# A change to a kernel

A Trainium2 kernel in raw Bass. Each change is traced through the code before it is run; then its result is given, and at the end why.

## The inputs

From the reference program:

~~~python
D_MODEL = 1024
BATCH = 1
SEQ = 1024
DEPTH = 1
HEAD_DIM = 64
D_A = D_MODEL // 4
D_B = 3 * D_MODEL // 8
D_C = 3 * D_MODEL // 8
D_MIX = D_A + D_B + D_C
N_HEADS_A = D_A // HEAD_DIM
N_BLOCKS_B = D_B // HEAD_DIM
N_HEADS_C = D_C // HEAD_DIM
CHUNK = 128
CONV_B = 4
LRU_C = 8.0
LORA_W = 64
LORA_A = 64
LORA_G = 128
D_FF = 2816
CONV_FF = 3
N_MOD = 6
EPS = 1e-6
LN_EPS = 1e-5
GN_EPS = 64e-5
P_A = 2 * D_A
P_B = 2 * D_B
P_C = 3 * D_C + LORA_W + LORA_A + LORA_G
P_IN = P_A + P_B + P_C
_first_inputs = first_inputs
_narrow_inputs = first_inputs
CHUNK_2 = 64
D_MIX_2 = D_MODEL
S5_WIDTH = D_MIX_2 // 2
S5_GROUP = 16
S5_GROUPS = S5_WIDTH // S5_GROUP
S5_STATE = 64
S5_DT_MIN = 0.001
S5_DT_MAX = 0.1
RET_WIDTH = D_MIX_2 - S5_WIDTH
RET_HEADS = 4
RET_DV = RET_WIDTH // RET_HEADS
RET_DK = RET_DV // 2
D_IN = S5_WIDTH + 2 * RET_HEADS * RET_DK + 2 * RET_WIDTH
CONV_W = 3
ROPE_BASE = 10000.0
DEEPNORM_ALPHA = (2.0 * DEPTH) ** 0.25
DEEPNORM_BETA = (8.0 * DEPTH) ** -0.25
def setup_inputs(seed=0):
    out = dict(first_inputs(seed))
    for name, value in second_inputs(seed + 1).items():
        if name != "x":
            out[name + "_2"] = value
    return out
def setup_inputs(seed=0):
    import zlib
    import numpy as np
    out = dict(_drawn_inputs(seed))
    spreads = {}
    factors = {'rwkv_k_k': 2.694, 's5_lambda_re_2': 3.237, 's5_glu_b_2': 8.0, 's5_out_gain_2': 4.303}
    for name, (base, spread) in spreads.items():
        noise = np.random.default_rng([zlib.crc32(name.encode()), seed]).standard_normal(out[name].shape)
        drawn = base * np.exp(spread * noise) if base else spread * noise
        out[name] = __import__('jax').numpy.asarray(drawn.astype(out[name].dtype))
    for name, factor in factors.items():
        out[name] = (out[name] * factor).astype(out[name].dtype)
    return out
~~~

## The kernel

This version passes the check below. Parts that the changes do not touch are left out, as marked.

~~~python
from contextlib import ExitStack
import numpy as np
import concourse.bass as bass
from concourse import mybir
F32 = mybir.dt.float32
BF16 = mybir.dt.bfloat16
F32R = mybir.dt.float32r
I32 = mybir.dt.int32
ALU = mybir.AluOpType
ACT = mybir.ActivationFunctionType
P = 128
D = 1024
S = 1024
# ... lines 14 to 22 left out
CH = 128
NC = S // CH
S5_T = 8
S5_G = 32
S5_N = S // S5_T
# ... lines 28 to 43 left out
for _name, _n in [("ident", 128), ("ones", 128), ("block_ones", 128), ("block_mean", 128), ("causal", 128),
# ... lines 45 to 51 left out
def shape_constants():
    c = np.zeros((P, NCONST), np.float32)
    def put(name, a):
        at, n = CONST[name]
# ... lines 56 to 58 left out
    put("ident", r == k)
# ... lines 60 to 63 left out
    m1 = (r64 % 2 == 1) & (k64 == r64 - 1)
    m1t = (r64 % 2 == 0) & (k64 == r64 + 1)
# ... lines 66 to 70 left out
    heads = np.arange(4, dtype=np.float64)
    lg = np.log1p(-(2.0 ** (-5.0 - heads)))
    same = (r // 64) == (k // 64)
    decay = (np.concatenate([np.where(same, np.exp(np.abs(r - k) * g), 0.0) * 64.0 ** -0.5 for g in lg], 1))
    tcol = np.arange(P)
    xi = np.concatenate([np.exp(((tcol % 64)[None, :] + 1.0) * lg[2 * i + tcol // 64][:, None]) for i in range(2)], 1)
    ret = np.concatenate([decay, xi], 1).astype(np.float32)
    put("ret_zeta", np.stack([np.where(tcol // 64 == j, np.exp((63.0 - (tcol % 64)) * x) * 64.0 ** -0.5, 0.0)
                              for j in range(2) for x in lg], 1))
    put("head0", (r < 64))
    put("head1", (r >= 64))
# ... lines 82 to 88 stand in the diff
    cos, sin = np.cos(ang), np.sin(ang)
    rope = np.stack([np.concatenate([cos] * 4, 0), np.concatenate([-sin, sin] * 2, 0)], 1).astype(np.float32)
    n_row = np.broadcast_to(np.arange(S5_N, dtype=np.float32), (P, S5_N)).copy()
    return {"const": c, "keep": keep, "ret": ret, "rope": rope, "n_row": n_row}
def build(nc, a):
    with ExitStack() as ctx:
        sems, counts = {}, {}
        def E(name):
            if name not in sems:
                sems[name] = ctx.enter_context(nc.semaphore(name))
            return sems[name]
        def sb(name, shape, dt=F32):
            return ctx.enter_context(nc.sbuf_tensor(name, shape, dt))
        with nc.sbuf_tensor("work", [P, 47, S], F32) as W:
            pass
        HR0 = sb("rounded_0_7", [P, 8, S], F32R)
        HR = sb("rhs_rounded", [P, 8, S], F32R)
        HH = sb("hidden_rounded", [P, 11, S], F32R)
        M27 = sb("slots_27_41", [P, 15, S])
        WR = sb("weights_rounded", [P, 3, S], F32R)
        M45 = sb("slots_45_46", [P, 2, S])
        slot_47 = sb("slot_47", [P, S])
        par = sb("par", [P, NVEC])
# ... lines 112 to 118 stand in the diff
        lru_w = W[:, LRUW, 0:768].rearrange("p (g i n) -> p g i n", g=2, i=3)
        PT = [ctx.enter_context(nc.psum_tensor(f"pt{i}", [P, S], F32)) for i in range(4)]
        def w(slot):
            if slot >= 48:
                return EX[:, slot - 48, :]
            return W[:, slot, :] if slot < 47 else slot_47[:, :]
        def col(name, i=0, n=1):
            return par[:, COL[name] + i:COL[name] + i + n]
        def const(name):
            at, n = CONST[name]
            return cst[:, at:at + n]
        def small(at, n=1):
            return sm[:, at:at + n]
        def bank(b):
            return PT[b // 2][:, (b % 2) * 512:(b % 2) * 512 + 512]
# ... lines 134 to 137 left out
        RR, KK, VV, XWA, XG = 21, 24, 27, 30, 31
        Z, B, GG, BV = 0, 3, (6, 7, 32), (33, 34, 37)
# ... lines 140 to 142 left out
        CA, CB_, CC, CD = (8, 9, 10), (11, 12, 13), (14, 15, 38), (39, 40, 41)
# ... lines 144 to 154 left out
        def pt(name):
            return PT[place[name] % 4]
# ... lines 157 to 168 left out
        BESIDE = (("c1", "c4", "c7"), ("c2", "c5", "c8"), ("o0", "o1", "o2"))
        for i in range(3):
            first, second, third = BESIDE[i]
# ... lines 172 to 174 left out
            use(first, "dve")
            use(f"kks{i}", "dve")
            use(f"kkb{i}", "dve")
            use(second, "dve")
            use(f"bon{i}", "dve")
            use(third, "dve")
        for step, later in (("gm", (3,)), ("gv", (4, 5)), ("gb", (6, 7))):
            for i in range(3):
                use(f"{step}{i}", "dve")
# ... lines 184 to 190 left out
        S5_STEPS = {"A": (("br", "act"), ("brs", "act"), ("tp", "dve")), "B": (("xs", "dve"), ("xx", "dve")), "C": (("yy", "act"),)}
        ORDER2 = ["u0", "u1", "u2", "u3", "q0", "q1", ("swap", 0), ("A", 0), ("B", 0), "k0", ("swap", 1), ("C", 0), "k1",
                  ("swap", 2), ("A", 1), ("B", 1), "V0", ("swap", 3), ("C", 1), "g0", ("A", 2), ("B", 2), "V1", ("C", 2), "g1",
                  ("A", 3), ("B", 3), "g2", ("C", 3), "g3"]
# ... lines 195 to 203 left out
        job2 = {nm: n for n, (nm, _) in enumerate(JOBS2)}
# ... lines 205 to 231 left out
        def did(eng, ins, name):
            counts[name] = counts.get(name, 0) + 1
            ins.then_inc(E(name), 1)
            eng.wait_ge(E(name), counts[name])
            return counts[name]
# ... lines 237 to 248 left out
        job1 = {nm: n for n, (nm, _) in enumerate(JOBS1)}
# ... lines 250 to 253 left out
        def p1_lo(n):
            return M45[:, :, :].rearrange("p a n -> p (a n)").bitcast(BF16)[:, (n % 3) * S:(n % 3) * S + S]
# ... lines 256 to 259 left out
        def lo(slot, i):
            return w(slot + i // 2).bitcast(BF16)[:, (i % 2) * S:(i % 2) * S + S]
# ... lines 262 to 278 left out
        def row_sums(pe, name, src, counts):
            claim(pe, name)
            for k, s in enumerate(src):
                pe.wait_ge(E("squares"), counts[k])
                for h in range(2):
                    ins = pe.matmul(pt(name)[0:1, h * 512:h * 512 + 512], const("ones")[:, 0:1],
                                    w(s)[:, h * 512:h * 512 + 512], start=(k == 0), stop=(k == 7), skip_group_check=True)
            ins.then_inc(E("pt_filled"), 1)
        def row_kept(act, name):
            filled(act, name)
            emptied(act, act.activation(w(ROW)[0:1, :], pt(name)[0:1, :], ACT.Copy), name, "act")
        def row_columns(pe, name, row):
            claim(pe, name)
            pe.wait_ge(E("pt_emptied_act"), ordinal[row])
            for st in range(8):
                ins = pe.matmul(pt(name)[:, st:st + 1], w(ROW)[0:1, st * P:(st + 1) * P], const("ones")[0:1, 0:1],
                                start=True, stop=True, skip_group_check=True)
            ins.then_inc(E("pt_filled"), 1)
        def token_rows(pe, name, ready, rows):
            claim(pe, name)
            pe.wait_ge(E(ready[0]), ready[1])
            for st in range(8):
                ins = pe.matmul(pt(name)[:, st * P:(st + 1) * P], rows(st), const("ident"), start=True, stop=True,
                                skip_group_check=True)
            ins.then_inc(E("pt_filled"), 1)
        def one_row(st):
            return small(RS + st).to_broadcast([P, P])
        def head_rows(pe, name, ready, at):
            claim(pe, name)
            pe.wait_ge(E(ready[0]), ready[1])
            for st in range(8):
                for h in range(2):
                    ins = pe.matmul(pt(name)[h * HD:(h + 1) * HD, st * P:(st + 1) * P],
                                    small(at + 2 * st + h).to_broadcast([P, HD]), const("ident"), start=True, stop=True,
# ... lines 313 to 327 left out
        def linear(pe, name, weights, rhs_slots, wait=None, ready=None):
# ... lines 329 to 332 left out
            for h in range(2):
                for k, s in enumerate(rhs_slots):
# ... lines 335 to 338 left out
            ins.then_inc(E("pt_filled"), 1)
        def bank_a(i):
            return PT[i][:, 0:512]
        def bank_b(i):
            return PT[i][:, 512:1024]
        def half(n):
            return slice(64 * n, 64 * n + 64)
# ... lines 346 to 368 stand in the diff
        def wv(i):
            return w(CB_[i])[:, 384:640]
        def zu(i):
            return w(CB_[i])[:, 640:896]
        def rbuf(i):
            return w(CB_[i])[:, 896:1024]
        def seqmaj(i, n, h):
            return w(CC[i])[:, n * P + h * 64:n * P + h * 64 + 64]
        def z_and_mv(i, h, rows):
            return W[rows, CC[i]:CD[i] + 1:CD[i] - CC[i], h * 64:h * 64 + 64]
        def gbuf(i):
            return w(CC[i])[:, 512:576]
        def s_scaled(i):
            return w(CC[i])[:, 576:640]
        def state(i):
            return w(CC[i])[:, 640:704]
        def s_ended(i):
            return w(CC[i])[:, 704:768]
        def both(base, i, step, tt):
            return W[:, base + i:base + i + step + 1:step, tt]
        def core_pool(pool):
            pool.wait_ge(E("pt_filled"), place["c8"] + 1)
            for s in CA + CC:
                did(pool, pool.memset(w(s), 0.0), "core_zeroed")
            def units(c):
                for i in range(3):
                    if c > 1:
                        pool.wait_ge(E("solve_done"), 9 * (c - 2) + 6 + i + 1)
                    did(pool, pool.tensor_copy(inverse(c, i).rearrange("p (x n) -> p x n", x=4),
                                               const("unit").unsqueeze(1).to_broadcast([P, 4, 64])), "inverse_unit")
            units(0)
            pool.wait_ge(E("p_end"), 3)
            for c in range(NC):
                if c < NC - 1:
                    units(c + 1)
                for i in range(3):
                    if c > 0:
                        pool.wait_ge(E("state_new"), 3 * (c - 1) + i + 1)
                    did(pool, pool.tensor_scalar(s_scaled(i), state(i), small(PMID + 8 * i + c), None, ALU.mult), "pool_step")
                    did(pool, pool.tensor_scalar(s_ended(i), s_scaled(i), small(PEND + 8 * i + c), None, ALU.mult),
                        "state_scaled")
        def core_act(act):
# ... lines 411 to 432 stand in the diff
                did(act, act.activation(W[:, CD[0]:CD[2] + 1, 0:P], bank(6)[:, 0:384].rearrange("p (i n) -> p i n", i=3),
                                        ACT.Copy), "mv_kept")
                for i in range(3):
                    act.wait_ge(E("solve_done"), 9 * c + 0 + i + 1)
                    did(act, act.activation(wv(i)[half(0)], bank_a(i)[half(0), 0:256], ACT.Copy), "solve_kept")
                for i in range(3):
                    act.wait_ge(E("solve_done"), 9 * c + 3 + i + 1)
                    did(act, act.activation(wv(i)[half(1)], bank_b(i)[half(1), 0:256], ACT.Copy), "solve_kept")
# ... lines 441 to 480 stand in the diff
            for i in range(3):
# ... lines 482 to 489 stand in the diff
                scores_copy(c, 1)
                add(c, 3)
                scores_copy(c, 2)
                add(c, 4)
                if c < NC - 1:
                    for i in range(3):
                        begin(c + 1, i)
                for i in range(3):
# ... lines 498 to 503 stand in the diff
            def span_of(c):
                return slice(c * CH, (c + 1) * CH)
            def tok(c, q):
                return slice(c * CH + 64 * q, c * CH + 64 * q + 64)
# ... lines 508 to 560 stand in the diff
                    pe.wait_ge(E("scores_kept"), 6 * c + 2 * i + 2)
                    for h in range(2):
                        ins = mm(bank(6)[:, i * P + h * 64:i * P + h * 64 + 64], scores(i, h, 2), seqmaj(i, 3, h))
                ins.then_inc(E("mv_done"), 1)
            def solves(c):
                pe.wait_ge(E("mv_kept"), c + 1)
                for i in range(3):
                    pe.wait_ge(E("inverse_ready"), 18 * c + 15 + i + 1)
                    for h in range(2):
                        for q in range(2):
                            ins = mm(bank_a(i)[half(q), h * P:h * P + P], inv(c, i, h, 1, half(q)), z_and_mv(i, h, half(q)),
                                     q == 0 or h == 0, q == 0)
                    ins.then_inc(E("solve_done"), 1)
                for i in range(3):
                    pe.wait_ge(E("solve_kept"), 9 * c + 0 + i + 1)
                    for h in range(2):
                        ins = mm(bank_b(i)[half(1), h * P:h * P + P], crossing(i, h), wv(i)[half(0), h * P:h * P + P])
                    ins.then_inc(E("solve_done"), 1)
                for i in range(3):
                    pe.wait_ge(E("solve_kept"), 9 * c + 3 + i + 1)
                    for h in range(2):
                        ins = mm(bank_a(i)[half(1), h * P:h * P + P], inv(c, i, h, 1, half(1)),
                                 wv(i)[half(1), h * P:h * P + P], False, True)
                    ins.then_inc(E("solve_done"), 1)
                for i in range(3):
                    pe.wait_ge(E("solve_kept"), 9 * c + 6 + i + 1)
                    for h in range(2):
                        mm(bank_b(i)[half(h), 0:P], zu(i)[:, h * P:h * P + 64], scores(i, h, 1))
                    for h in range(2):
                        ins = mm(bank_b(i)[half(h), P:192], zu(i)[:, h * P:h * P + 64], seqmaj(i, 1, h))
# ... lines 591 to 639 stand in the diff
                    sp.wait_ge(E("w_split"), NJOBS1 - 1 + m)
                else:
                    sp.wait_ge(E("pt_filled"), place[f"o{m - 2}"] + 1)
                sp.dma_start(w(WRAW + (NJOBS1 + m) % 2)[:, 0:640], a["w_out"][m][:, 0:640]).then_inc(E(f"w_in{(NJOBS1 + m) % 2}"), 16)
                if m == 0:
                    sp.wait_ge(E("pt_filled"), place["c8"] + 1)
                    sp.dma_start(W[:, XP[0]:XP[0] + 5, :], a["xT"][:, 0:5, :]).then_inc(E("x_in0"), 16)
# ... lines 647 to 659 left out
        def wout_pe(pe, m, halves):
# ... lines 661 to 665 left out
            for h in halves:
                for k, s in enumerate(YAB):
# ... lines 668 to 676 left out
        def after_core_pe(pe):
            for i in range(3):
                stats_matmuls(pe, f"gm{i}", Z + i, 1, const("block_mean"), None)
            wout_pe(pe, 3, (0, 1))
            for i in range(3):
                pe.wait_ge(E("gn_squares"), i + 1)
                token_sums(pe, f"gv{i}", w(RR + i), heads_of(), 2)
# ... lines 684 to 694 left out
            token_sums(pe, "ss2", w(SQ2[0]), const("ones")[:, 0:1], 1)
# ... lines 696 to 699 left out
            token_sums(pe, "ssf", w(SQF[0]), const("ones")[:, 0:1], 1)
# ... lines 701 to 717 left out
        def after_core_act(act):
            for i in range(3):
                act.wait_ge(E("pt_emptied_dve"), ordinal[f"gm{i}"])
                did(act, act.activation(w(RR + i), w(Z + i), ACT.Square), "gn_squares")
# ... lines 722 to 733 left out
        def after_core_dve(dve):
            def V_(ins, name="dve_step"):
                return did(dve, ins, name)
            for i in range(3):
                dve.wait_ge(E("o_kept"), 3 * (NC - 1) + i + 1)
                filled(dve, f"gm{i}")
                V_(dve.tensor_tensor(w(Z + i), w(Z + i), pt(f"gm{i}")[:, :], ALU.subtract), "pt_emptied_dve")
# ... lines 741 to 748 left out
            for i in range(3):
                filled(dve, f"gb{i}")
                V_(dve.scalar_tensor_tensor(w(Z + i), w(Z + i), col("rwkv_ln_w", i), pt(f"gb{i}")[:, :], ALU.mult, ALU.mult),
                   "pt_emptied_dve")
                V_(dve.scalar_tensor_tensor(w(Z + i), w(Z + i), col("rwkv_ln_b", i), w(BV[i]), ALU.add, ALU.add))
                V_(dve.tensor_tensor(w(YC[i]), w(Z + i), w(GG[i]), ALU.mult), "y_c")
# ... lines 755 to 779 left out
        def add_square(dve, squares, base, k):
            if k >= 1:
                dve.wait_ge(E("squares"), base + k + 1)
# ... lines 783 to 795 left out
        def hidden_lo(j):
            return M27[:, j // 2, :].bitcast(BF16)[:, (j % 2) * S:(j % 2) * S + S]
# ... lines 798 to 814 left out
        def up_pt(t, half, j, g):
            return PT[(FFN_PT[t] + 30 * half + 2 * j + g) % 4]
        def down_pt(t, half, m):
            return PT[(FFN_PT[t] + 30 * half + 2 * FH + m) % 4]
# ... lines 819 to 892 left out
        def right(t, p):
            first, second = slice(0, 512), slice(512, 1024)
            if p == 0:
                return (lambda k: x_hi(t, k)[:, first]), (lambda k: lo(HLO, k)[:, first])
            if p == 1:
                return (lambda k: x_hi(t, 4 + k)[:, first]), (lambda k: lo(HLO, 4 + k)[:, first])
            if p == 6:
                return (lambda k: x_hi(t, 4 + k)[:, second]), (lambda k: lo(HLO, 4 + k)[:, second])
            name = {2: "T3", 3: "T1", 4: "T2", 5: "T4"}[p]
            return (lambda k: t_hi(t, name, k)), (lambda k: t_lo(t, name, k))
        def end_bank(b):
            return PT[(FFN_PT[1] + b // 2) % 4][:, (b % 2) * 512:(b % 2) * 512 + 512]
# ... lines 905 to 914 left out
        def half_of(n):
            return slice(n * 512, n * 512 + 512)
# ... lines 917 to 972 left out
        def ffn_pool(pool, t):
            def low(dst, raw, high, name):
                did(pool, pool.tensor_tensor(dst, raw, high.bitcast(F32), ALU.subtract), name)
            def plain(j, g):
# ... lines 977 to 980 left out
                did(pool, pool.tensor_tensor(flat_hi(at, D).rearrange("p (k n) -> p k n", n=P),
                                             tile_raw(0, j, g).rearrange("p (k n) -> p k n", n=P),
                                             const("ones").unsqueeze(1).to_broadcast([P, D // P, P]), ALU.mult), "pool_step")
# ... lines 984 to 1008 left out
        def ffn_pe(pe, t, later=None):
# ... lines 1010 to 1012 left out
            def passes(out, whi, wlo, ks, rhs_hi, rhs_lo, first, last, wait=None):
                for k in ks:
                    if wait:
                        wait(k)
                    pe.matmul(out, whi[:, k * P:k * P + P], rhs_hi(k), start=first and k == ks[0], stop=False,
# ... lines 1018 to 1034 left out
            def fast(half, j):
# ... lines 1036 to 1046 left out
                for p in range(7):
# ... lines 1048 to 1061 left out
                    ins = passes(tile[:, half_of(h)], flat_hi(at, 512), flat_lo(at, 512), range(4), *right(t, p), p < 4, True)
# ... lines 1063 to 1107 left out
        def ffn_act(act, t, cw, cb, later=None):
            tmp = M27[:, TMPS - 27, :]
            def t_part(name):
                for k in range(4):
# ... lines 1112 to 1114 left out
                    did(act, act.activation(t_hi(t, name, k), t_raw(t, name, k), ACT.Copy), "t_hi")
            def high(half, j, ps):
                for p in ps:
# ... lines 1118 to 1124 left out
                    did(act, act.activation(flat_hi(fast_block(half, j, p), 512), block_raw(half, j, BLOCKS[p]), ACT.Copy),
                        "ffn_w_hi")
            def high_down(half, m):
                down_free(act, t, half, m)
                load_in(act, loads_down(t, half, m))
                did(act, act.activation(flat_hi(down_at(m), WCOLS), down_raw(m), ACT.Copy), "ffn_w_hi")
            def kept(half, j, n):
# ... lines 1132 to 1135 left out
                did(act, act.activation(kept_at(n), up_pt(t, half, j, n % 2)[:, 0:512], ACT.Copy), "ffn_kept")
# ... lines 1137 to 1150 left out
            def hidden(half, j):
                act.wait_ge(E("ffn_product"), FT * t + half * FH + j + 1)
                did(act, act.activation(HH[:, j, :], tmp, ACT.Copy), "ffn_hidden_hi")
# ... lines 1154 to 1201 left out
        def ffn_dve(dve, t, cw, gain, alpha, later=None):
# ... lines 1203 to 1266 left out
            def conv(half, j):
# ... lines 1268 to 1270 left out
                did(dve, dve.scalar_tensor_tensor(tmp[:, 1:], gate[:, :S - 1], col(cw, FT + f), tmp[:, 1:],
                                                  ALU.mult, ALU.add), "dve_step")
                did(dve, dve.scalar_tensor_tensor(tmp[:, 2:], gate[:, :S - 2], col(cw, f), tmp[:, 2:],
# ... lines 1274 to 1465 left out
        def mixer2_pool(pool):
# ... lines 1467 to 1472 left out
            def bc(m, q):
                return m[:, 8 * q:8 * q + 8, :].unsqueeze(2).to_broadcast([P, 8, 8, 16])
            def pw(m, q, rev, j0=0):
# ... lines 1476 to 1478 left out
                return v.rearrange("p j g -> p g j").unsqueeze(3).to_broadcast([P, 8, 8, 16])
            def view(slot):
                return w(slot).rearrange("p (g j c) -> p g j c", g=8, j=8)
            def inputs(q):
# ... lines 1483 to 1485 left out
                for dst, m1, m2, op, sem in ((BR, QR, QI, ALU.add, "br_ready"), (BRS, QI, QR, ALU.subtract, "brs_ready")):
                    G_(pool.tensor_tensor(view(dst), bc(B1, q), pw(m1, q, True), ALU.mult))
# ... lines 1488 to 1518 left out
            for it in ORDER2:
# ... lines 1520 to 1531 left out
                elif it[0] == "B" and it[1] == 0:
# ... lines 1533 to 1543 left out
        def mixer2_pe(pe):
            def mm(o, l, r, start=True, stop=True):
                return pe.matmul(o, l, r, start=start, stop=stop, skip_group_check=True)
            def three(o, whi, wlo, xhi, xlo, first, last):
                mm(o, whi, xhi, first, False)
# ... lines 1549 to 1552 left out
            def proj2(it):
# ... lines 1554 to 1556 left out
                for h in range(2):
                    seq = slice(h * 512, h * 512 + 512)
# ... lines 1559 to 1566 left out
            def first_pair():
# ... lines 1568 to 1570 left out
                for k in range(8):
                    pe.wait_ge(E("x2_split"), k + 1)
                    for n in range(2):
                        for h in range(2):
                            seq = slice(h * 512, h * 512 + 512)
# ... lines 1576 to 1579 left out
            def values(r):
                for v in (2 * r, 2 * r + 1):
                    claim(pe, f"b2v{v}")
                for kp in range(4):
                    n = job2[f"V{r}k{kp}"]
                    pe.wait_ge(E("w_split"), NJOBS1 + n + 1)
                    for s in range(4):
                        tok = slice((4 * r + s) * P, (4 * r + s + 1) * P)
                        v = 2 * r + s // 2
                        out = pt(f"b2v{v}")[:, (s % 2) * 512:(s % 2) * 512 + 512]
                        for k2 in range(2):
                            k = 2 * kp + k2
                            cols = slice(k2 * 512, k2 * 512 + 512)
                            mm(out, hi(H + k)[:, tok], p1_hi(n)[:, cols], k == 0, False)
                        for k2 in range(2):
                            k = 2 * kp + k2
                            cols = slice(k2 * 512, k2 * 512 + 512)
                            mm(out, lo(HLO, k)[:, tok], top_half(p1_hi(n)[:, cols]), False, False)
                        for k2 in range(2):
                            k = 2 * kp + k2
                            cols = slice(k2 * 512, k2 * 512 + 512)
                            ins = mm(out, top_half(hi(H + k)[:, tok]), p1_lo(n)[:, cols], False, k == 7)
# ... lines 1602 to 1612 left out
            def s5_step(step, q):
                if step == "A":
                    pe.wait_ge(E("br_ready"), q + 1)
                    per_group(f"br{q}", lambda o, g: pe.transpose(o, grp(BR, g), const("ident")))
                    pe.wait_ge(E("brs_ready"), q + 1)
                    per_group(f"brs{q}", lambda o, g: pe.transpose(o, grp(BRS, g), const("ident")))
# ... lines 1619 to 1628 left out
                if step == "B":
# ... lines 1630 to 1633 left out
                if step == "C":
# ... lines 1635 to 1642 left out
            for it in ORDER2:
# ... lines 1644 to 1651 left out
                elif it[0] == "swap":
                    i = it[1]
                    linear(pe, f"swap{i}", lambda k: const("swap_halves"), [Q2 + i],
# ... lines 1655 to 1658 left out
            def scores_of(i):
                for hh in range(2):
                    claim(pe, f"sc{2 * i + hh}")
                for st in range(8):
                    tok = slice(st * P, (st + 1) * P)
                    for hh in range(2):
                        rows = slice(64 * hh, 64 * hh + 64)
                        ins = mm(pt(f"sc{2 * i + hh}")[:, tok], w(K2 + i)[rows, tok], w(Q2 + i)[rows, tok])
                        if st == 7:
                            ins.then_inc(E("pt_filled"), 1)
            def keys(i):
                per_group(f"kt{i}", lambda o, st: pe.transpose(o, w(K2 + i)[:, st * P:(st + 1) * P], const("ident")))
# ... lines 1671 to 1691 left out
            def retained(i, st):
# ... lines 1693 to 1708 left out
                for j in range(2):
                    n = 2 * st + j
                    for hh in range(2):
                        rows = slice(64 * hh, 64 * hh + 64)
# ... lines 1713 to 2014 left out
        def mixer2_dve(dve):
            def V_(ins, name="dve_step"):
                return did(dve, ins, name)
# ... lines 2018 to 2087 left out
            for it in ORDER2:
                if isinstance(it, str):
                    continue
                step, q = it
# ... lines 2092 to 2104 left out
                    V_(dve.tensor_tensor(g3(w(TP)), const("ident").unsqueeze(1).to_broadcast([P, 8, P]),
                                         c(DCOL)[:, gs].unsqueeze(2).to_broadcast([P, 8, P]), ALU.mult))
# ... lines 2107 to 2274 left out
        def _(sp):
# ... lines 2276 to 2298 left out
            sp.dma_start(keep[:, :], a["keep"]).then_inc(E("early_in"), 16)
# ... lines 2300 to 2324 left out
        def _(pe):
# ... lines 2326 to 2364 left out
            for g in range(2):
# ... lines 2366 to 2368 left out
                for t in range(4):
                    tok = slice((4 * g + t) * P, (4 * g + t + 1) * P)
# ... lines 2371 to 2422 left out
            for i in range(3):
                first, second, third = BESIDE[i]
# ... lines 2425 to 2446 left out
        def _(act):
            for q in range(2):
                act.dma_start(W[:, X + 2 * q:X + 2 * q + 2, :], a["xT"][:, 2 * q:2 * q + 2, :]).then_inc(E(f"x_in{q}"), 16)
                if q == 0:
                    act.dma_start(cst[:, :], a["const"]).then_inc(E("par_in"), 16)
# ... lines 2452 to 2539 left out
            for i in range(3):
                first, second, third = BESIDE[i]
# ... lines 2542 to 2566 left out
        def _(dve):
            def V_(ins, name="dve_step"):
                return did(dve, ins, name)
# ... lines 2570 to 2686 left out
            for i in range(3):
                first, second, third = BESIDE[i]
# ... lines 2689 to 2724 left out
def second_arrays(g, tiles, spread):
    def stack(top, bottom):
        both = np.concatenate([top.transpose(1, 0, 2), bottom.transpose(1, 0, 2)], 0)
# ... lines 2728 to 2794 left out
~~~

## The check

Each version is built for the chip and then run in the instruction-level simulator with its race detector on. The run must end, and the outputs must be finite and agree with the reference within bounds. A version can fail by a data race, a semaphore race, a deadlock, NaN or inf, wrong values, a read of memory that it has not written, or a refusal by the build. The simulator fills memory that was never written with NaN and refuses most reads of bytes that still belong to an earlier tile. The race detector takes semaphore waits and drains, with what follows from them, as order. Queue order serves between TensorE's matmuls and transposes, except in the row-tile case below; on another engine it does not order a compute instruction's write after an earlier compute instruction's read, whatever the distance. It also counts as data races, when nothing orders them, two engines on one PSUM bank and 32-partition quadrant, reads included; two matmuls from different row tiles of one tiling mode into one bank and quadrant; and two Pool instructions in which different Q7 cores both read or both write the same 16 partitions, the cores being counted from each operand's start partition. A wait on an engine's compute instruction covers its earlier compute instructions. Most reads of SBUF or PSUM bytes last written under another tensor's name are refused, padding included.

## Change 1, to the kernel above

~~~diff
--- before.py
+++ after.py
@@ -82,7 +82,7 @@
     put("sgn_re", np.where(r < 64, -1.0, 1.0))
     put("sgn_im", np.where(r < 64, 1.0, -1.0))
     put("ret_chunk", np.stack([np.exp(64 * lg[2 * i + tcol // 64]) for i in range(2)], 1))
-    keep = np.concatenate([(r < 64) & (k >= 0), r <= k, r < k, r <= k, m1, m1t], 1).astype(np.int32)
+    keep = np.concatenate([(r < 64) & (k >= 0), r <= k, r < k, r <= k, m1, m1t, m1t, m1], 1).astype(np.int32)
     half = 32
     freqs = np.float32(10000.0) ** (-np.arange(half, dtype=np.float32) / np.float32(half))
     ang = (np.arange(S, dtype=np.float32)[None, :] * freqs.astype(np.float32)[:, None]).astype(np.float64)
@@ -112,7 +112,7 @@
         cst = sb("cst", [P, NCONST])
         sm = sb("small", [P, 320])
         bs = sb("sgu_bias", [P, 2, P])
-        keep = sb("keep", [P, 640], I32)
+        keep = sb("keep", [P, 768], I32)
         EX = sb("slots_48_51", [P, 4, S])
         LRUW, LORAW = 34, 51
         lora_w = EX[:, LORAW - 48, 0:768].rearrange("p (g n) -> p g n", g=2)
@@ -346,23 +346,24 @@
         def crossing(i, h):
             return w(CA[i])[half(0), h * 512 + 64:h * 512 + 128]
         def level_t(i, h, n, rows):
-            at = 128 + h * 320 + n * 64
+            at = 128 + (h ^ (i == 2)) * 320 + n * 64
             return w(CD[i])[rows, at:at + 64]
         def level_masks():
             at, n = CONST["level2"][0], 64 * len(LEVELS)
             return cst[:, at:at + n].rearrange("p (b n) -> p b n", n=64).unsqueeze(1).to_broadcast([P, 2, 5, 64])
         def x_of(i):
-            return bank_a(i)[:, 0:128]
+            return PT[i][:, :].rearrange("p (h n) -> p h n", h=2)[:, :, 0:64]
         def t_of(i):
-            return bank_a(i)[:, 128:384]
-        def score_bank(i, h):
-            return (bank_b(0), bank_b(1), bank_b(2), bank(7), bank_b(0), bank_b(1))[2 * i + h]
+            return PT[i][:, 64:832].rearrange("p (k n) -> p k n", n=192)[:, :, 0:64]
+        def score_bank(h):
+            return bank(6 + h)
+        FOUR = {(0, 0): 0, (0, 1): 1, (1, 1): 2, (1, 0): 3}
         def scores(i, h, n):
             return w(CA[i])[:, h * 512 + n * P:h * 512 + n * P + P]
         def inverse(c, i):
             return w(CD[i])[:, 768:1024] if c % 2 else w(CB_[i])[:, 0:256]
         def inv(c, i, h, transposed, rows):
-            at = h * P + transposed * 64
+            at = 64 * FOUR[h, transposed]
             return inverse(c, i)[rows, at:at + 64]
         def xbuf(i):
             return w(CB_[i])[:, 256:384]
@@ -411,22 +412,18 @@
             act.wait_ge(E("core_zeroed"), 6)
             def x_kept(c, n, i):
                 act.wait_ge(E("x_done"), 15 * c + 3 * n + i + 1)
-                did(act, act.activation(xbuf(i), x_of(i), ACT.Copy), "x_kept")
+                did(act, act.activation(xbuf(i).rearrange("p (h n) -> p h n", h=2), x_of(i), ACT.Copy), "x_kept")
             def o_kept(c):
                 for i in range(3):
                     act.wait_ge(E("o_done"), 3 * c + i + 1)
-                    did(act, act.activation(w(Z + i)[:, c * CH:(c + 1) * CH], bank_b(i)[:, 256:384], ACT.Copy), "o_kept")
+                    did(act, act.activation(w(Z + i)[:, c * CH:(c + 1) * CH], bank_a(i)[:, 256:384], ACT.Copy), "o_kept")
             for c in range(NC):
                 for i in range(3):
                     x_kept(c, 0, i)
-                if c > 0:
-                    o_kept(c - 1)
-                for i in range(3):
-                    x_kept(c, 1, i)
                 for i in range(3):
                     act.wait_ge(E("transposed"), 3 * c + i + 1)
-                    did(act, act.activation(w(CC[i])[:, 0:512], bank_b(i), ACT.Copy), "seq_major")
-                for n in range(2, 5):
+                    did(act, act.activation(w(CC[i])[:, 0:512], bank(6 + i % 2), ACT.Copy), "seq_major")
+                for n in range(1, 5):
                     for i in range(3):
                         x_kept(c, n, i)
                 act.wait_ge(E("mv_done"), c + 1)
@@ -441,40 +438,46 @@
                 for i in range(3):
                     act.wait_ge(E("solve_done"), 9 * c + 6 + i + 1)
                     did(act, act.activation(zu(i), bank_a(i)[:, 0:256], ACT.Copy), "solve_kept")
-            o_kept(NC - 1)
-        def l_of(i):
-            return PT[3][:, :].rearrange("p (h n) -> p h n", h=2)[:, :, i * P:(i + 1) * P]
+                o_kept(c)
+        def l_at(i):
+            return 64 + 64 * i
+        def l_four(i):
+            return PT[3][:, :].rearrange("p (k n) -> p k n", n=256)[:, :, l_at(i):l_at(i) + 64]
+        def turned_at(i):
+            return (512, 768, 256)[i]
+        def l_turned(i):
+            first, second = sorted((l_at(i) + 256, turned_at(i)))
+            step = second - first
+            base = min(first, S - 2 * step)
+            return PT[3][:, base:base + 2 * step].rearrange("p (k n) -> p k n", k=2)[:, :, first - base:first - base + 64]
         def core_dve(dve):
             def V_(ins, name="dve_step"):
                 return did(dve, ins, name)
-            def heads(ap):
-                return ap.rearrange("p (h n) -> p h n", h=2)
+            def four(ap):
+                return ap.rearrange("p (k n) -> p k n", k=4)
             dve.wait_ge(E("core_zeroed"), 6)
             dve.wait_ge(E("early_in"), 48)
             def begin(c, i):
                 dve.wait_ge(E("inverse_unit"), 3 * c + i + 1)
                 dve.wait_ge(E("l_done"), c + 1)
-                V_(dve.copy_predicated(heads(inverse(c, i)), keep[:, 512:640].unsqueeze(1).to_broadcast([P, 2, P]), l_of(i)),
-                   "inverse_ready")
+                V_(dve.copy_predicated(four(inverse(c, i)), four(keep[:, 512:768]), l_four(i)), "inverse_ready")
                 V_(dve.tensor_tensor(w(CD[i])[:, P:768].rearrange("p (h b n) -> p h b n", h=2, b=5),
-                                     l_of(i)[:, :, 64:P].unsqueeze(2).to_broadcast([P, 2, 5, 64]),
-                                     level_masks(), ALU.mult), "levels_ready")
+                                     l_turned(i).unsqueeze(2).to_broadcast([P, 2, 5, 64]), level_masks(), ALU.mult),
+                   "levels_ready")
             def add(c, n):
                 for i in range(3):
                     dve.wait_ge(E("t_done"), 15 * c + 3 * n + i + 1)
-                    if n < 4:
-                        V_(dve.tensor_tensor(inverse(c, i), inverse(c, i), t_of(i), ALU.add), "inverse_ready")
-                    else:
-                        turned = heads(inverse(c, i))[:, :, 64:P]
-                        V_(dve.tensor_tensor(turned, turned, heads(t_of(i))[:, :, 64:P], ALU.add), "inverse_ready")
+                    blocks = slice(0, 4) if n < 4 else slice(1, 3)
+                    held = four(inverse(c, i))[:, blocks, :]
+                    V_(dve.tensor_tensor(held, held, t_of(i)[:, blocks, :], ALU.add), "inverse_ready")
             def scores_copy(c, i):
                 dve.wait_ge(E("products_done"), 3 * c + i + 1)
                 for h in range(2):
                     V_(dve.copy_predicated(w(CA[i])[:, h * 512 + 64:h * 512 + 512], keep[:, 64:512],
-                                           score_bank(i, h)[:, 64:512]), "scores_kept")
+                                           score_bank(h)[:, 64:512]), "scores_kept")
             def state_next(c):
                 for i in range(3):
-                    dve.wait_ge(E("o_kept"), 3 * c + i + 1)
+                    dve.wait_ge(E("chunk_done"), 3 * c + i + 1)
                     dve.wait_ge(E("state_scaled"), 3 * c + i + 1)
                     V_(dve.scalar_tensor_tensor(state(i), bank_b(i)[:, 192:256], small(PEND + 8 * i + c), s_ended(i),
                                                 ALU.mult, ALU.add), "state_new")
@@ -482,8 +485,6 @@
                 begin(0, i)
             for c in range(NC):
                 add(c, 0)
-                if c > 0:
-                    state_next(c - 1)
                 add(c, 1)
                 scores_copy(c, 0)
                 add(c, 2)
@@ -498,6 +499,8 @@
                     dve.wait_ge(E("rg_done"), 3 * c + i + 1)
                     V_(dve.tensor_tensor(rbuf(i), bank_b(i)[:, 0:P], w(RR + i)[:, c * CH:(c + 1) * CH], ALU.add), "r_ready")
                     V_(dve.tensor_copy(gbuf(i), bank_b(i)[:, P:192]), "g_ready")
+                if c < NC - 1:
+                    state_next(c)
         def core_pe(pe):
             def mm(out, lhs, rhs, start=True, stop=True):
                 return pe.matmul(out, lhs, rhs, start=start, stop=stop, skip_group_check=True)
@@ -508,53 +511,66 @@
             def l_products(c):
                 if c > 0:
                     pe.wait_ge(E("mv_kept"), c)
+                def l(i, at, h, q, out, first, second):
+                    return mm(PT[3][half(out), at:at + 64], w(first + i)[half(h), tok(c, q)], w(second + i)[half(h), tok(c, q)])
                 for i in range(3):
-                    for x, (left, right) in enumerate(((Z + i, B + i), (B + i, Z + i))):
-                        for h, q in ((0, 0), (1, 1), (0, 1), (1, 0)):
-                            at = h * 512 + i * P + x * 64
-                            ins = mm(PT[3][half(q), at:at + 64], w(left)[half(h), tok(c, q)], w(right)[half(h), tok(c, q)])
+                    at = l_at(i)
+                    l(i, at, 0, 0, 0, Z, B)
+                    l(i, at + 512, 1, 1, 1, B, Z)
+                    l(i, at, 0, 1, 1, Z, B)
+                    l(i, at + 512, 1, 0, 0, B, Z)
+                    l(i, at + 256, 0, 0, 0, B, Z)
+                    l(i, at + 768, 1, 0, 1, Z, B)
+                    ins = l(i, at + 256, 0, 1, 1, B, Z)
+                    if i == 2:
+                        ins.then_inc(E("l_even"), 1)
+                    l(i, at + 768, 1, 1, 0, Z, B)
+                for i in range(3):
+                    if i == 2:
+                        pe.wait_ge(E("l_even"), c + 1)
+                    for q in range(2):
+                        ins = l(i, turned_at(i), 1, q, 1 - q, B, Z)
                 ins.then_inc(E("l_done"), 1)
             def level_x(c, n):
                 for i in range(3):
                     pe.wait_ge(E("inverse_ready"), 18 * c + 3 * n + i + 1)
                     if n == 0:
                         pe.wait_ge(E("levels_ready"), 3 * c + i + 1)
+                        if c > 0:
+                            pe.wait_ge(E("o_kept"), 3 * (c - 1) + i + 1)
+                            pe.wait_ge(E("state_new"), 3 * (c - 1) + i + 1)
                     for h in range(2):
                         for q in range(2):
-                            ins = mm(x_of(i)[half(q), h * 64:h * 64 + 64], level_t(i, h, n, half(q)),
-                                     inv(c, i, h, 0, half(q)))
+                            ins = mm(x_of(i)[half(q), h, :], level_t(i, h, n, half(q ^ h)), inv(c, i, h, 0, half(q ^ h)))
                     ins.then_inc(E("x_done"), 1)
             def level_t_step(c, n):
                 for i in range(3):
                     pe.wait_ge(E("x_kept"), 15 * c + 3 * n + i + 1)
+                    if n < 4:
+                        for h in range(2):
+                            for q in range(2):
+                                mm(t_of(i)[half(q ^ h), FOUR[h, 0], :], inv(c, i, h, 1, half(q)),
+                                   xbuf(i)[half(q), h * 64:h * 64 + 64])
                     for h in range(2):
                         for q in range(2):
-                            if n < 4:
-                                mm(t_of(i)[half(q), h * P:h * P + 64], inv(c, i, h, 1, half(q)),
-                                   xbuf(i)[half(q), h * 64:h * 64 + 64])
-                        for q in range(2):
-                            ins = mm(t_of(i)[half(q), h * P + 64:h * P + P], xbuf(i)[half(q), h * 64:h * 64 + 64],
+                            ins = mm(t_of(i)[half(q), FOUR[h, 1], :], xbuf(i)[half(q), h * 64:h * 64 + 64],
                                      inv(c, i, h, 1, half(q)))
                     ins.then_inc(E("t_done"), 1)
-            def transposes(c):
-                for i in range(3):
-                    if c > 0:
-                        pe.wait_ge(E("o_kept"), 3 * (c - 1) + i + 1)
-                        pe.wait_ge(E("state_new"), 3 * (c - 1) + i + 1)
-                    for x, s in enumerate((Z + i, B + i, KK + i, VV + i)):
-                        ins = pe.transpose(bank_b(i)[:, x * P:x * P + P], w(s)[:, span_of(c)], const("ident"))
-                    ins.then_inc(E("transposed"), 1)
+            def transposes(c, i):
+                if i == 2:
+                    pe.wait_ge(E("seq_major"), 3 * c + 1)
+                for x, s in enumerate((Z + i, B + i, KK + i, VV + i)):
+                    ins = pe.transpose(bank(6 + i % 2)[:, x * P:x * P + P], w(s)[:, span_of(c)], const("ident"))
+                ins.then_inc(E("transposed"), 1)
             def products(c, i):
                 tt = span_of(c)
-                pe.wait_ge(E("seq_major"), 3 * c + (2, 3, 3)[i])
-                if i == 2:
-                    pe.wait_ge(E("scores_kept"), 6 * c + 2)
-                for h in range(2):
-                    mm(score_bank(i, h)[:, 256:512], w(KK + i)[half(h), tt], both(Z, i, 21, tt)[half(h)])
-                for h in range(2):
-                    mm(score_bank(i, h)[:, 128:256], w(B + i)[half(h), tt], w(RR + i)[half(h), tt])
-                for h in range(2):
-                    ins = mm(score_bank(i, h)[half(0), 64:128], w(B + i)[half(h), tok(c, 0)], w(Z + i)[half(h), tok(c, 1)])
+                if i == 0:
+                    pe.wait_ge(E("seq_major"), 3 * c + 3)
+                else:
+                    pe.wait_ge(E("scores_kept"), 6 * c + 2 * i)
+                for x, s in enumerate((B + i, KK + i)):
+                    for h in range(2):
+                        ins = mm(score_bank(h)[:, x * 256:x * 256 + 256], w(s)[half(h), tt], both(Z, i, 21, tt)[half(h)])
                 ins.then_inc(E("products_done"), 1)
             def values(c):
                 for i in range(3):
@@ -591,49 +607,54 @@
                     ins.then_inc(E("rg_done"), 1)
             def ends(c):
                 for i in range(3):
+                    for h in range(2):
+                        mm(bank_a(i)[half(h), 256:384], zu(i)[:, h * P + 64:h * P + P], scores(i, h, 1), True, False)
+                    for h in range(2):
+                        mm(bank_a(i)[half(h), 256:384], seqmaj(i, 3, h), scores(i, h, 3), False, False)
+                if c < NC - 1:
+                    for i in range(3):
+                        pe.wait_ge(E("g_ready"), 3 * c + i + 1)
+                        for h in range(2):
+                            mm(bank_b(i)[half(h), 192:256], seqmaj(i, 2, h), seqmaj(i, 3, h), True, False)
+                        for h in range(2):
+                            mm(bank_b(i)[half(h), 192:256], seqmaj(i, 1, h), zu(i)[:, h * P + 64:h * P + P], False, False)
+                for i in range(3):
                     pe.wait_ge(E("r_ready"), 3 * c + i + 1)
-                    pe.wait_ge(E("g_ready"), 3 * c + i + 1)
                     pe.wait_ge(E("state_scaled"), 3 * c + i + 1)
                     for h in range(2):
-                        mm(bank_b(i)[half(h), 256:384], zu(i)[:, h * P + 64:h * P + P], scores(i, h, 1), True, False)
-                    for h in range(2):
-                        mm(bank_b(i)[half(h), 256:384], seqmaj(i, 3, h), scores(i, h, 3), False, False)
-                    for h in range(2):
-                        ins = mm(bank_b(i)[half(h), 256:384], s_scaled(i)[half(h)], rbuf(i)[half(h)], False, True)
+                        ins = mm(bank_a(i)[half(h), 256:384], s_scaled(i)[half(h)], rbuf(i)[half(h)], False, True)
+                    ins.then_inc(E("o_done"), 1)
                     if c < NC - 1:
                         for h in range(2):
-                            mm(bank_b(i)[half(h), 192:256], seqmaj(i, 2, h), seqmaj(i, 3, h), False, False)
-                        for h in range(2):
-                            mm(bank_b(i)[half(h), 192:256], seqmaj(i, 1, h), zu(i)[:, h * P + 64:h * P + P], False, False)
-                        for h in range(2):
                             ins = mm(bank_b(i)[half(h), 192:256], gbuf(i)[half(h)], s_scaled(i)[half(h)], False, True)
-                    ins.then_inc(E("o_done"), 1)
+                        ins.then_inc(E("chunk_done"), 1)
             pe.wait_ge(E("pt_emptied_dve"), ordinal["o2"])
             pe.wait_ge(E("core_zeroed"), 6)
             l_products(0)
             for c in range(NC):
                 level_x(c, 0)
+                transposes(c, 0)
+                transposes(c, 1)
                 level_t_step(c, 0)
-                if c > 0:
-                    ends(c - 1)
+                transposes(c, 2)
                 level_x(c, 1)
-                transposes(c)
                 level_t_step(c, 1)
                 products(c, 0)
                 level_x(c, 2)
+                level_t_step(c, 2)
                 products(c, 1)
-                level_t_step(c, 2)
                 level_x(c, 3)
+                level_t_step(c, 3)
                 products(c, 2)
-                level_t_step(c, 3)
                 level_x(c, 4)
+                level_t_step(c, 4)
                 values(c)
-                level_t_step(c, 4)
                 if c < NC - 1:
                     l_products(c + 1)
                 solves(c)
-            ends(NC - 1)
+                ends(c)
             pe.wait_ge(E("o_kept"), 3 * NC)
+            pe.wait_ge(E("g_ready"), 3 * NC)
         def after_core_sp(sp):
             for m in range(8):
                 if m < 2:
~~~

### Trace

1. The diff in order.
 - `keep` gains two 64-column masks, 640 to 768 int32 columns (+512 bytes per partition).
 - `level_t` swaps the head index for i == 2. `x_of` and `t_of` now span both banks of PT[i], `score_bank(h)` is bank 6 or 7, and `FOUR` reorders the inverse blocks.
 - `core_act`: x copies are 3-D, `o_kept` reads `bank_a`, the transposes are read from bank 6 or 7, and `o_kept(c)` moves to the end of its own chunk.
 - `l_four` and `l_turned` give a new PT[3] layout. `begin` and `add` use four blocks.
 - `state_next` waits on the new `chunk_done` and moves to the end of the chunk.
 - PE: new `l_products` with `l_even`, new row/half pairings, `transposes(c, i)`, `products`, `ends(c)`, and a new issue order.

2. Masks and layout. The 640 columns were 4×128 + 2×64; two more 64s make 768, which fits `keep`, and `four(keep[:, 512:768])` is m1, m1t, m1t, m1. `FOUR` puts (0,0), (0,1), (1,1), (1,0) at 0, 64, 128, 192, so the untransposed blocks are 0 and 3 and the masks agree. NVEC and NCONST are left out, so no space total can be formed; the growth is 512 bytes.

3. Does `l_turned` name the right columns?
 - i=0: 320 and 512, step 192, base 320, giving 320:384 and 512:576.
 - i=1: 384 and 768, step 384, base min(384, 256) = 256, offset 128, giving 384:448 and 768:832.
 - i=2: sorted 256 and 448, step 192, base 256, so head 1 comes first.

 The `h ^ (i == 2)` in `level_t` undoes exactly that last order. `l_four` uses 64, 128, 192 plus multiples of 256, so 256, 512 and 768 are free for the turned blocks.

4. Row tiles in `l_products`. Head 0 writes columns below 512 (bank 6) from row tile 0; head 1 writes bank 7 from row tile 1. The exception is the turned block of i=2, at 256 in bank 6 from rows 64-127. `pe.wait_ge(E("l_even"), c + 1)` waits on `l(2, at + 256, 0, 1, 1, B, Z)`, the last row-0 write there, so the pair is ordered.

5. Row tiles in the levels.
 - x, head 0: bank a, half(q) from row q. x, head 1: bank b, half(q) from row 1-q.
 - t blocks sit at columns 64, 256, 448 and 640. The first three are in bank a, half q from row q. Block 3 is in bank b, half(q^1) from row q.

 Each bank and half keeps one row tile. Head 1's untransposed inverse is stored with swapped halves, by `l(i, at + 768, 1, 0, 1, Z, B)` and its twin; `level_t(..., half(q ^ h))` with `inv(..., half(q ^ h))` reads them that way, so values agree. `add(c, 4)` touches blocks 1:3, exactly those written at n = 4.

6. Engine access to PT[0..2]. `level_t_step` waits `x_kept`, `add` waits `t_done`, and the next `level_x` waits `inverse_ready`. Counts for c=0: `begin` gives 1-3, adds 0 to 4 give 4-18; `level_x(0, 4)` waits 13, 14, 15, i.e. add 3. `solves` waits 16-18, after add 4 has read bank a.

7. `ends(c)` in the same chunk. Its first bank-a writes follow the `solve_kept` 9c+6+i+1 wait in `solves`, after `zu` was copied out. Its bank-b writes wait `g_ready`, which follows the `r_ready` read. `start=True` clears only that bank and half; bank a and bank b each hold one open group per half, so no partial sum is lost. The Trainium skill's PSUM page describes that clearing per bank and 32-partition quadrant. `level_x(c+1, 0)` waits `o_kept` and `state_new` of chunk c, which also separates the row-h writes of `gbuf` in bank b from the row-(1-q) writes.

8. Does any wait cycle exist? For c=0: ACT does x_kept 0, then `seq_major` 0 and 1; PE's `transposes(0, 2)` waits `seq_major` 1, which needs only transpose 0. DVE's `state_next(0)` waits `chunk_done` after supplying r and g. Pool's chunk-1 step waits `state_new`. At c = 7 neither `chunk_done` nor `state_next` occurs. The cycle closes nowhere; every wait is met.

9. Banks 6 and 7 through one chunk. L blocks are read before `levels_ready`, which `level_x(c, 0)` waits for on all three i before the transposes. `transposes(c, 2)` waits `seq_major` 3c+1; `products(c, 0)` waits 3c+3; `products(c, 1)` waits `scores_kept` 6c+2; `products(c, 2)` waits 6c+4. Each new writer follows the preceding reader up to here.

10. The next writer of bank 6 is `values(c)`, untouched by the diff:
 `pe.wait_ge(E("scores_kept"), 6 * c + 2 * i + 2)` then `mm(bank(6)[:, i * P + h * 64:...], ...)`.
 Formerly no score lay in bank 6. Now `score_bank(0)` is bank 6 for every i, and `products(c, 2)` fills it. For c=0, `values` i=0 waits only 2 and i=1 only 4; the read of bank 6 by `scores_copy(0, 2)`, h=0, is increment 5. Does something else order it? DVE's order is add(0,3), scores_copy(0,2), add(0,4). PE between `products(0, 2)` and `values(0)` runs `level_x(0, 4)`, which waits `inverse_ready` 13-15, all from add 3, and `level_t_step(0, 4)`, which waits `x_kept`. ACT's `x_kept` waits only `x_done`. `scores_kept` 5 or `inverse_ready` 16 is awaited by PE no earlier than i=2 of `values` or `solves`.

11. So the matmuls of `values(0)` for i=0 (columns 0:128) and i=1 (128:256) are unordered with the DVE read of `score_bank(0)[:, 64:512]`. The columns overlap on 64:256, and even disjoint ones would share bank and quadrants. The PSUM page says a TensorE write and a VectorE read of one bank and quadrant must be kept apart by a semaphore. Every chunk repeats it.

12. `l_products(c+1)` rewrites banks 6 and 7 after `mv_kept`, and by then `values` i=2 has waited 6c+6, so bank 7 is safe.

13. Weighing: arithmetic, layout, row tiles and waits elsewhere hold. On likely timing the score copy may finish in time, but between these two engines the detector counts only waits and drains, with what follows from them, and none orders this pair. The forecast is a data race on PSUM bank 6 between `values` and the last score copy, already in chunk 0.

Verdict before the run: it fails with a data race (chance of passing: 5 in 100).

### Result

The version failed with a data race.

~~~text
PsumBankConflict: PSUM bank conflict (core 0): PE WRITE(pt3) and the earlier DVE READ(pt3) both use PSUM bank 6, partitions 0-31, and nothing orders them: the earlier instruction is DVE instruction #301 and engine PE is only synchronized with DVE instructions through #300.
Prior Instruction I-20191 : DVE CopyPredicated wait:S[products_done]>=3 out=[dt.float32@work_set+10304:[[48128, 128], [1, 448]]] in=[dt.int32@keep_set+64:[[768, 128], [1, 448]], dt.float32@pt3_set+64:[[1024, 128], [1, 448]]]  update:S[scores_kept]++1
Current Instruction I-3866 :  PE Matmult wait:S[scores_kept]>=2 out=[dt.float32@pt3_set:[[1024, 128], [1, 64]]] in=[dt.float32@work_set+14720:[[48128, 128], [1, 64]], dt.float32@work_set+8448:[[48128, 128], [1, 128]]] start_tensor_calc=True stop_tensor_calc=True tile_size=(128, 128) tile_position=(0, 0) 
~~~

## Trying a fix

Steps 10 and 11 found it. The PE write waits `scores_kept` >= 2 in chunk 0, covering DVE through #300; the earlier read of `pt3`, DVE #301, waits `products_done` >= 3, so it is `scores_copy(0, 2)` for h=0, reading bank 6 through `score_bank(0)`.

~~~diff
--- before.py
+++ after.py
@@ -575,5 +575,5 @@
             def values(c):
                 for i in range(3):
-                    pe.wait_ge(E("scores_kept"), 6 * c + 2 * i + 2)
+                    pe.wait_ge(E("scores_kept"), 6 * c + 6)
                     for h in range(2):
                         ins = mm(bank(6)[:, i * P + h * 64:i * P + h * 64 + 64], scores(i, h, 2), seqmaj(i, 3, h))
~~~

Six increments of `scores_kept` per chunk make 6c+6 the last score copy, so every matmul of `values(c)` follows both DVE reads of banks 6 and 7. No cycle arises: `scores_copy(c, 2)` needs `products(c, 2)` and `add(c, 3)`, whose PE work is issued before `values(c)`. The remaining risk is a second fault that this race hid, in `ends`, in the values or in a left-out part; the printed waits and layouts recount cleanly, so passing is likely. Chance of passing: 88 in 100.

The patched version passed the check.

The run confirms that the missing order was the fault; the patched version was not run on a chip. "covering DVE through #300" is false: `scores_kept` 2 ends at `scores_copy(0, 0)`, and the later tie is `inverse_ready` 15. For i=0 and 1, count 6c+5 would clear bank 6; 6c+6 also orders their matmuls after the bank 7 copy, which they need not await.

## Why change 1 failed

The deciding rule is in the message and in the Trainium skill's PSUM page: a TensorE write and a VectorE read in one bank and quadrant need a semaphore, even at disjoint columns. Before the change no score bank was 6, so the staggered wait in `values` had only its operands to guard. By that page an overlap in time on a chip raises `PSUM_COLLISION`, and the colliding reads mostly get wrong data; this kernel's timing there was not run.

The trace in hindsight. The forecast was right, by the true cause. Step 10 decided it: it set the waits of `values` against the last copy and looked for PE's latest other tie to DVE. Step 11 gave the columns and the bank rule.

Step 2 left the space total open because `NVEC` and `NCONST` are left out; the patched version, with the same buffers, passed, so it fits. That pass also supports, in the simulator, the layout, row-tile, deadlock and `ends` findings of steps 3 to 9.

To carry over. When a change moves PSUM operands into a bank that an unchanged later block writes, recount that block's waits against the last reader in the bank's new use, and count by bank and quadrant even where the columns are disjoint.
